# A change to a kernel

A Trainium2 kernel in raw Bass. Each change is traced through the code before it is run; then its result is given, and at the end why.

## The inputs

From the reference program:

~~~python
D_MODEL = 1024
BATCH = 1
SEQ = 1024
DEPTH = 1
GRID_W = 64
HEAD_DIM = 64
D_MIX = D_MODEL
A_HEADS = 8
A_KV_HEADS = 2
B_HEADS = 8
A_WIDTH = A_HEADS * HEAD_DIM
A_KV_WIDTH = A_KV_HEADS * HEAD_DIM
B_WIDTH = B_HEADS * HEAD_DIM
SPLITS = (A_WIDTH, A_KV_WIDTH, A_KV_WIDTH, A_WIDTH, B_WIDTH, B_WIDTH, B_WIDTH, B_WIDTH)
D_IN = sum(SPLITS)
Q_BLOCK = 128
AXIS_DIM = HEAD_DIM // 2
ROPE_PAIRS = AXIS_DIM // 2
ROPE_THETA = 10000.0
NA_KH = 8
NA_KW = 16
NA_COL_BLOCK = 16
NA_BAND = NA_COL_BLOCK + NA_KW
EPS = 1e-6
A_HEAD_DIM = 64
A_WIDTH_2 = A_HEADS * A_HEAD_DIM
DECAY_LORA = 64
ICLR_LORA = 64
DECAY_SCALE = 0.6065306597
GN_EPS = 64e-5
QK_NOPE_DIM = 64
QK_ROPE_DIM = 32
V_HEAD_DIM = 64
Q_LORA_RANK = 256
KV_LORA_RANK = 128
B_WIDTH_2 = B_HEADS * V_HEAD_DIM
NORM_EPS = 1e-6
N_BRANCHES = 2
SHIFT_COLS = 3 * A_WIDTH_2 + DECAY_LORA + ICLR_LORA
IN_COLS = SHIFT_COLS + A_WIDTH_2 + Q_LORA_RANK + KV_LORA_RANK + QK_ROPE_DIM + B_WIDTH_2 + N_BRANCHES * D_MODEL
def setup_inputs(seed=0):
    out = dict(first_inputs(seed))
    for name, value in second_inputs(seed + 1).items():
        if name != "x":
            out[name + "_2"] = value
    return out
def setup_inputs(seed=0):
    import zlib
    import numpy as np
    out = dict(_drawn_inputs(seed))
    spreads = {}
    factors = {'norm_gain': 8.0,
     'q_norm_a': 8.0,
     'k_norm_a': 8.0,
     'na_rpb': 8.0,
     'b_gate_2': 8.0,
     'k_k_2': 49.144,
     'gn_bias_2': 58.593,
     'g_q_2': 8.0,
     'g_kv_2': 7.947,
     'w0_2': 3.376,
     'w_decay_up_2': 6.012,
     'w_iclr_up_2': 2.888,
     'k_a_2': 8.0,
     'gn_gain_2': 8.0}
    for name, (base, spread) in spreads.items():
        noise = np.random.default_rng([zlib.crc32(name.encode()), seed]).standard_normal(out[name].shape)
        drawn = base * np.exp(spread * noise) if base else spread * noise
        out[name] = __import__('jax').numpy.asarray(drawn.astype(out[name].dtype))
    for name, factor in factors.items():
        out[name] = (out[name] * factor).astype(out[name].dtype)
    return out
~~~

## The kernel

This version passes the check below. Parts that the changes do not touch are left out, as marked.

~~~python
from contextlib import ExitStack
import numpy as np
import concourse.bass as bass
from concourse import mybir
F = mybir.dt.float32
R = mybir.dt.float32r
I32 = mybir.dt.int32
ALU = mybir.AluOpType
ACT = mybir.ActivationFunctionType
X = mybir.AxisListType.X
KB = 1024
T = 1024
# ... lines 13 to 17 left out
C_MD, C_MS, C_MI, C_MDT, C_MOT, C_I64, C_INV, C_ONE2 = 512, 576, 640, 704, 768, 832, 896, 912
# ... lines 19 to 29 left out
def constants():
# ... lines 31 to 34 left out
    same = (p[:, None] // 64) == (p[None, :] // 64)
# ... lines 36 to 41 left out
    c[:, C_MD:C_MD + 64] = (s < t) & blk
    c[:, C_MS:C_MS + 64] = s < t
    c[:, C_MI:C_MI + 64] = s <= t
    c[:, C_MDT:C_MDT + 64] = (t < s) & blk
    c[:, C_MOT:C_MOT + 64] = (t < s) & ~blk
# ... lines 47 to 54 left out
    ang = np.concatenate([ar, ar, ac, ac], 1).astype(np.float64)
    sign = np.where((np.arange(64) // 16) % 2 == 0, -1.0, 1.0)
    c[:, C_COS:C_COS + 512] = np.cos(ang).reshape(8, 128, 64).transpose(1, 0, 2).reshape(128, 512)
    c[:, C_SIN:C_SIN + 512] = (np.sin(ang) * sign).reshape(8, 128, 64).transpose(1, 0, 2).reshape(128, 512)
    c[:, C_RST:C_RST + 1024] = (np.arange(T) % 64 != 0)[None]
    return c.astype(np.float32)
class Event:
    tables_known = False
    def __init__(self, sem, engine=None, step=1):
        self.sem, self.engine, self.step, self.n, self.at = sem, engine, step, 0, {}
    def up(self, key):
        self.n += self.step
        self.mark(key)
        if self.engine is not None:
            self.engine.last = (self.sem, self.n)
        return self.step
# ... lines 71 to 73 left out
        self.at[key] = self.n
    def __getitem__(self, key):
        return self.sem, (self.at[key] if Event.tables_known else self.at.get(key, 0))
class Engine:
    def __init__(self):
        self.last, self.at = None, {}
    def end(self, phase):
        self.at[phase] = self.last
# ... lines 82 to 89 left out
class Waits:
    def __init__(self, engine):
        self.engine, self.seen = engine, {}
    def wait_ge(self, sem, value):
        if Event.tables_known and value and self.seen.get(id(sem), 0) < value:
            self.seen[id(sem)] = value
            self.engine.wait_ge(sem, value)
def bc(ap, dim, n):
    shape = list(ap.shape)
    shape.insert(dim, n)
    return ap.unsqueeze(dim).to_broadcast(shape)
def tile128(i):
    return slice(128 * i, 128 * i + 128)
def half512(half):
    return slice(512 * half, 512 * half + 512)
def build(nc, a, out):
    ctx = ExitStack()
    with ctx:
        EVENTS = []
        def event(name, engine=None, step=1):
# ... lines 110 to 118 left out
        PE, ACTE, DVE, POOL = Engine(), Engine(), Engine(), Engine()
        EVERY = (PE, ACTE, DVE, POOL)
        ps_all = ctx.enter_context(nc.psum_tensor("ps", [128, 4096], F))
        banks = [ps_all[:, 512 * i:512 * (i + 1)] for i in range(8)]
        ALL = tuple(range(8))
        HIGH = tuple(range(6))
# ... lines 125 to 130 stand in the diff
        WST = sb([128, 2048], F, RW)
        WHI = [sb([128, 2048], R, RW + (8 + 8 * i) * KB) for i in range(2)]
        WLO = [sb([128, 2048], R, RW + (24 + 8 * i) * KB) for i in range(2)]
# ... lines 134 to 184 left out
        TU, CU_, MP = 256, 4, 2
# ... lines 186 to 241 left out
        def mask(col, n):
            return bc(cst(col, 64), 1, n)
# ... lines 244 to 311 left out
        d_y = [landing(f"y{n}") for n in range(2)]
# ... lines 313 to 318 left out
        prep_mm, turn_tr, gram_mm, inv_mm, plan_mm, chain_mm, norm_mm, lat_tr = by(
# ... lines 320 to 322 left out
        qk_hi, v_out, g_out, dense_out, prep_a, inv_a, plan_a, norm_a, lat_a, merge_a = by(
# ... lines 324 to 326 left out
        qk_lo, mixed_v, resid_v, prep_v, gram_v, inv_v, plan_v, chain_v, norm2_v, lat_v, merge_v = by(
# ... lines 328 to 377 left out
        HEADS = ((512, 2), (0, 4), (256, 4))
# ... lines 379 to 412 left out
        STAGE_US, NAT_US, INV_US, CHAIN_US, NORM_US, LOAD_US, OFFSET = 0.94, 0.61, 0.57, 0.67, 0.54, 8, 18
# ... lines 414 to 490 left out
        def pe_program(e, w):
            held = [[] for _ in range(8)]
            rot = [0]
            def bank_at(key, b, *emptied):
                for ev, k in held[b]:
                    w.wait_ge(*ev[k])
                held[b] = list(emptied)
                where[key] = b
                return banks[b]
# ... lines 500 to 644 left out
            def band_scores(m):
# ... lines 646 to 650 left out
                for x, (q, k) in enumerate(((QH, KH), (QL, KH), (QH, KL))):
                    for s in range(2):
                        pr = slice(64 * s, 64 * s + 64)
# ... lines 654 to 732 left out
            def dense(il):
                for what, key, k in dense_walk(il, wt):
                    if what == "pause":
                        yield
                    elif what == "mm":
# ... lines 738 to 753 left out
                        if key[0] == "c":
                            i = 4 * key[2] + key[3]
                            dst = ps[:, 0:wplan[b][2]]
                            (lh, ll), (rh, rl) = (AH[:, k, tile128(i)], AL[:, k, tile128(i)]), (hi[:, k, :], lo[:, k, :])
                        else:
                            dst = ps
                            (lh, ll), (rh, rl) = ((hi[:, k, tile128(key[2])], lo[:, k, tile128(key[2])]),
                                                  (AH[:, k, half512(key[3])], AL[:, k, half512(key[3])]))
                        e.matmul(dst, lh, rh, start=k == 0, stop=False)
                        e.matmul(dst, lh, rl, start=False, stop=False)
                        m = e.matmul(dst, ll, rh, start=False, stop=k == 7)
                        if k == 7:
                            m.then_inc(dense_mm.sem, dense_mm.up(key))
            slot_turn = [0, 0]
            def unit(il, u):
# ... lines 769 to 771 left out
                AR, BK, BHN, KHN, VNN = S.AR, S.BK, S.BHN, S.KHN, S.VNN
                ARB, AKT, RKT = S.GM
                ND, NDT, NOT, B4, B6 = S.CH
                B3, B5 = S.NB[:, :, 0, :], S.NB[:, :, 1, :]
                ZA_, ZB_ = S.ZZ
                cols = slice(TU * h, TU * h + TU)
# ... lines 778 to 783 stand in the diff
                    for m in range(MP):
                        i = e.matmul(ps[:, 2 * m:2 * m + 2], sq[:, tile128(m)], cst(C_ONE2, 2), start=True, stop=True)
                    i.then_inc(prep_mm.sem, prep_mm.up((u, key)))
                def head_spread(key, emptied):
                    w.wait_ge(*prep_p[u, key, "spread"])
                    ps = mine((key, "spread"), emptied)
                    for m in range(MP):
# ... lines 791 to 796 left out
                for p0, name in ((0, "decay"), (64, "rate")):
                    ps = mine(name, (prep_a, (u, name)))
# ... lines 799 to 801 left out
                    m = e.matmul(ps[:, 0:TU], LW[p0:p0 + 64, tile128(j)], WA[p0:p0 + 64, cols], start=True, stop=True)
# ... lines 803 to 812 left out
                def turn(name, src, *ready):
                    ps = mine(("turn", name), (prep_a, (u, "turn", name)))
                    for r in ready:
                        w.wait_ge(*r)
                    for m in range(MP):
                        s = AR[:, 0, 2 * m:2 * m + 2, :].rearrange("p c t -> p (c t)") if name == "a" else src[:, tile128(m)]
# ... lines 819 to 821 left out
                turn("v", S.FV[:, 1:TU + 1], prep_v[u, "v1"])
# ... lines 823 to 826 left out
                ps = mine("bonus", (prep_v, (u, "bonus")))
                w.wait_ge(*prep_v[u, "bo"])
                m = e.matmul(ps[:, 0:TU], cst(C_BLK, 128), TM[:, :], start=True, stop=True)
                m.then_inc(prep_mm.sem, prep_mm.up((u, "bonus")))
                if u + 2 < NU:
# ... lines 832 to 850 stand in the diff
                    for x in range(CU_):
                        for q in range(2):
                            pq = slice(64 * q, 64 * q + 64)
                            i = e.matmul(ps[pq, 64 * x:64 * x + 64], lhs(pq, x), rhs(pq, x), start=True, stop=True)
# ... lines 855 to 865 stand in the diff
                w.wait_ge(*inv_a[u, "n2"])
                w.wait_ge(*inv_v[u, "n2t"])
                blocks("n4", whole(B4), whole(B3), (inv_a, (u, "n4")))
                blocks("n4t", whole(B3), whole(B4), (inv_v, (u, "n4t")))
                yield INV_US
                w.wait_ge(*prep_p[u, "d1"])
# ... lines 872 to 875 left out
                blocks("n8t", whole(ND), whole(NDT), (inv_a, (u, "n8t")))
                yield INV_US
                w.wait_ge(*inv_v[u, "d2"])
                blocks("d3", whole(NDT), whole(B6), (inv_v, (u, "d3")))
# ... lines 880 to 884 left out
                def full(key, lhs, rhs):
                    ps = mine(key, (inv_v, (u, key)))
# ... lines 887 to 892 stand in the diff
                w.wait_ge(*prep_a[u, "turn", "a"])
                full("z", S.BD, ZA_)
# ... lines 895 to 900 left out
                W_ = lambda x, pq, m: ZA_[pq, MP * x + m, 0:64]
                U_ = lambda x, pq, m: ZA_[pq, MP * x + m, 64:128]
                H_ = lambda buf: (lambda x, pq, m: buf[pq, m, 64 * x:64 * x + 64])
# ... lines 904 to 910 stand in the diff
                        for pairs in (((0, 0), (1, 1)), ((0, 1), (1, 0))):
                            for y, (l, r) in enumerate(terms):
                                for x, q in pairs:
                                    pq = slice(64 * q, 64 * q + 64)
                                    i = e.matmul(ps[q][64 * x:64 * x + 64, 64 * m:64 * m + 64], l(x, pq, m), r(x, pq, m),
                                                 start=y == 0, stop=y == len(terms) - 1)
                    i.then_inc(plan_mm.sem, plan_mm.up((u, name)))
                    yield INV_US
                il.need("z", j)
                while il.units < u:
                    yield 0
                yb = bank_at((u, "yb"), 3 * n + 2, (chain_v, (u, "y")))
                for c in range(CU_):
                    cur = c % 2
                    if c:
                        w.wait_ge(*chain_v[u, c - 1])
                    elif h:
# ... lines 928 to 934 stand in the diff
                        m = e.matmul(sp[64:128, 0:64], S.MTS[64:128, c, :], S2[64:128, cur, :], start=True, stop=True)
                        m.then_inc(chain_mm.sem, chain_mm.up((u, "state", c)))
                    e.matmul(yb[0:64, 64 * c:64 * c + 64], S2[0:64, cur, :], S.QSS[0:64, c, :], start=True, stop=True)
                    m = e.matmul(yb[64:128, 64 * c:64 * c + 64], S2[64:128, cur, :], S.QSS[64:128, c, :], start=True, stop=True)
                    m.then_inc(chain_mm.sem, chain_mm.up((u, "y", c)))
# ... lines 940 to 942 left out
                ps = mine("center", (norm2_v, (u, "yc")))
                w.wait_ge(*chain_v[u, "y"])
                m = e.matmul(ps[:, 0:TU], cst(C_BLKM, 128), S.YT[:, :], start=True, stop=True)
# ... lines 946 to 1033 left out
            def latent_value(x):
                n0, n1, i, c = m_pair(x)
                pts = [m_place(n)[3] for n in (n0, n1)]
                ob = bank_at(("ot", M_Z + x), 7, (attn_v, ("latent", x)))
                if i > 3:
                    w.wait_ge(*prob_lo[M_Z + n1, 0])
                w.wait_ge(*prob_hi[M_Z + n1, int(i > 3)])
# ... lines 1041 to 1093 left out
        def act_program(e, w):
# ... lines 1095 to 1126 left out
            def rope_squares(i, n):
                c0, heads = HEADS[n]
# ... lines 1129 to 1133 left out
            for n in range(3):
                wt.enter()
                c0 = (512, 0, 256)[n]
# ... lines 1137 to 1251 left out
            def band_turned(m):
                for s in range(2):
                    w.wait_ge(*prob_tr[m, s])
                    e.activation(PBN[m % 3][s][:, :], psum(("t", m, s))[:, 0:384], ACT.Copy).then_inc(prob_hi.sem, prob_hi.up((m, s)))
            def band_value(m):
# ... lines 1257 to 1259 left out
                e.activation(GTT[m % 2][:, :], psum(("ot", m))[:, 128:256], ACT.Copy).then_inc(value_t.sem, value_t.up(m))
            def mixed_part(i):
                w.wait_ge(*attn_v[15, "out"])
                w.wait_ge(*dense_mm["q", 3, 1])
                e.activation(AH[:, 0:4, tile128(i)], QKV[:, i, 0:512].rearrange("p (k c) -> p k c", c=128), ACT.Copy).then_inc(tile_hi.sem, tile_hi.up(("m", i)))
            def band_part(p, r):
                w.wait_ge(*attn_v[B_Z + 8 * p + 4 * r + 3, "out"])
                w.wait_ge(*dense_mm["q", 3, 1])
                e.activation(by_band(AH[:, 4 + p, half512(r)]), banded(MIXT[:, p, half512(r)]), ACT.Copy).then_inc(tile_hi.sem, tile_hi.up(("b", p, r)))
# ... lines 1269 to 1272 left out
            for p in range(4):
                wt.enter()
                for x, (what, half) in enumerate(QK):
                    wt.tick(24)
                    w.wait_ge(*dense_mm[what, p, half])
                    if what == "q":
                        e.activation(banded(QH[:, half512(half)]), by_band(psum(("band", what, p, half))), ACT.Copy).then_inc(
                            qk_hi.sem, qk_hi.up((what, p, half)))
                    else:
                        e.activation(KH[:, half512(half)], psum(("band", what, p, half)), ACT.Copy, scale=0.125).then_inc(qk_hi.sem, qk_hi.up((what, p, half)))
# ... lines 1283 to 1336 left out
            def dense(il):
                for what, key, k in dense_walk(il, wt):
                    if what == "pause":
                        yield
                    elif what == "out":
                        if key == ("c", 1, 0, 2):
                            for t, dst in enumerate((SINT, COST)):
                                w.wait_ge(*lat_v["angle", t])
                                e.activation(dst[:, :, :], dst[:, :, :], ACT.Sin).then_inc(lat_a.sem, lat_a.up(("sin", t)))
# ... lines 1346 to 1356 left out
                        e.activation(o, i, ACT.Copy).then_inc(dense_out.sem, dense_out.up(key))
            def unit(il, u):
# ... lines 1359 to 1361 left out
                ND, NDT, NOT, B4, B6 = S.CH
                B3 = S.NB[:, :, 0, :]
                ZA_ = S.ZZ[0]
                before = u - 2
                if u < 2:
                    for s in range(3):
# ... lines 1368 to 1375 stand in the diff
                    w.wait_ge(*prep_mm[u, name])
                    e.activation(dst[:, :], psum((u, name))[:, 0:TU], ACT.Sigmoid, bias=vec(bias, j)).then_inc(prep_a.sem, prep_a.up((u, name)))
# ... lines 1378 to 1392 left out
                def turn(name):
                    w.wait_ge(*turn_tr[u, name])
                    pv = psum((u, ("turn", name)))[:, 0:TU].rearrange("p (m c) -> p m c", c=128)
                    if name == "a":
                        e.activation(ZA_[:, 0:MP, 0:64], pv[:, :, 0:64], ACT.Copy)
                        e.activation(ZA_[:, MP:2 * MP, 0:64], pv[:, :, 64:128], ACT.Copy).then_inc(prep_a.sem, prep_a.up((u, "turn", "a")))
                    else:
                        e.activation({"b": S.BHN, "k": S.KHN, "v": S.VNN}[name][:, :, :], pv, ACT.Copy).then_inc(prep_a.sem, prep_a.up((u, "turn", name)))
# ... lines 1401 to 1412 left out
                def blocks_out(key, dst):
                    w.wait_ge(*inv_mm[u, key])
                    pv = psum((u, key))[:, 0:64 * CU_].rearrange("p (x c) -> p x c", x=CU_)
                    e.activation(dst, pv, ACT.Copy).then_inc(inv_a.sem, inv_a.up((u, key)))
# ... lines 1417 to 1422 left out
                w.wait_ge(*prep_p[u, "d1"])
                w.wait_ge(*inv_mm[u, "n4t"])
                blocks_out("n4", ND[:, :, :])
# ... lines 1426 to 1433 left out
                pv = psum((u, "f"))[:, 0:64 * CU_].rearrange("p (x c) -> p x c", x=CU_)
                for q in range(2):
                    pq = slice(64 * q, 64 * q + 64)
                    e.activation(S.BF[pq, :, 64 * q:64 * q + 64], pv[pq], ACT.Copy).then_inc(inv_a.sem, inv_a.up((u, "f", q)))
                yield INV_US
                for it in range(3):
                    yield INV_US
# ... lines 1441 to 1450 stand in the diff
                e.activation(S.ZAT[:, :], S.ZAT[:, :], ACT.Silu).then_inc(plan_a.sem, plan_a.up((u, "za")))
                while il.units < u:
# ... lines 1453 to 1460 left out
                e.activation(E1[:, :], S.YT[:, :], ACT.Square).then_inc(norm_a.sem, norm_a.up((u, "yc2")))
# ... lines 1462 to 1464 left out
            def late():
                for _ in range(LANDED):
                    yield
                for x in range(4):
                    w.wait_ge(*d_cn[x // 2]["all"])
                    two = slice(2 * x, 2 * x + 2)
# ... lines 1471 to 1486 left out
            for h in range(4):
                w.wait_ge(*prep_v["wa shift", h])
                e.activation(WA[0:64, TU * h:TU * h + TU], slots[h % 2].FR[0:64, 1:TU + 1], ACT.Tanh).then_inc(prep_a.sem, prep_a.up(("wa", h)))
# ... lines 1490 to 1500 left out
            def keys(j, half):
                w.wait_ge(*dense_mm["km", j, half])
                w.wait_ge(*lat_v["km", j, half])
                e.activation(KTM[0:64, 2 * j + 1, half512(half)], psum(("km", j, half))[64:128, :], ACT.Copy).then_inc(lat_a.sem, lat_a.up(("km", j, half)))
            for j, half in KEYS_FIRST:
                keys(j, half)
            def turn_queries(i):
                w.wait_ge(*lat_tr["qt", i, 1])
                e.activation(QTM[:, 4:8, tile128(i)], psum(("qt", i, 1))[0:96, :].rearrange("p (h c) -> p h c", c=128), ACT.Copy).then_inc(
                    lat_a.sem, lat_a.up(("qt", i, 1)))
            wt.enter()
            for i in range(NT):
                for g in range(2):
# ... lines 1514 to 1516 left out
                    e.activation(QN[i % 2][:, 384 * g:384 * g + 384], psum(("qn", i, g))[:, 0:384], ACT.Copy, scale=96.0 ** -0.5).then_inc(
# ... lines 1518 to 1528 left out
            def latent_products(tiles):
                for i in tiles:
                    w.wait_ge(*dense_mm["vn", i])
                    e.activation(VN[:, i, :], psum(("vn", i)), ACT.Copy, scale=0.5).then_inc(lat_a.sem, lat_a.up(("vn", i)))
            def split_outputs(k, half):
                w.wait_ge(*attn_v["latent", 8 * k + 7 - half])
                e.activation(YBH[:, k, half512(half)], ZT[:, k, half512(half)], ACT.Copy).then_inc(lat_a.sem, lat_a.up(("yb", k, half)))
            def spread_sums(x):
# ... lines 1537 to 1540 left out
                e.activation(RSB[x % 2].rearrange("p (s c) -> p s c", s=2), bc(RIN[:, c:c + 3:2], 2, 64), ACT.Copy).then_inc(lat_a.sem, lat_a.up(("sums", x)))
            for n in range(64 + 5):
                if m_valued(n + 1) is not None:
                    spread_sums(m_valued(n + 1))
                if 2 <= n < 66:
# ... lines 1546 to 1551 left out
                    e.activation(pt[:, 512 * half:wd], psum(("t", z, half))[:, 0:wd - 512 * half], ACT.Copy).then_inc(prob_hi.sem, prob_hi.up((z, half)))
# ... lines 1553 to 1606 left out
        def dve_program(e, w):
# ... lines 1608 to 1642 left out
            def rope(i, n):
                c0, heads = HEADS[n]
# ... lines 1645 to 1659 left out
            def rope_end(i, n):
                c0, heads = HEADS[n]
# ... lines 1662 to 1664 left out
                e.tensor_tensor(QKV[:, i, c0:c0 + wd], ROT[z][:, 0, 0:wd], ROT[z][:, 1, 0:wd], ALU.add).then_inc(rope_v.sem, rope_v.up(("done", i, n)))
# ... lines 1666 to 1736 left out
                e.reciprocal(RIN[:, c:c + 4], RSM[:, c:c + 4]).then_inc(attn_v.sem, attn_v.up((q, "sums")))
# ... lines 1738 to 1871 left out
            def residual(n, width, i):
                xs = XR[:, i, 256 * n:256 * n + width]
                w.wait_ge(*dense_mm["wo1", n + width // 256 - 1, i])
                w.wait_ge(*d_x[i]["residual"])
                e.tensor_tensor(xs, xs, psum(("wo1", n, i))[:, 0:width], ALU.add).then_inc(resid_v.sem, resid_v.up((n, i)))
# ... lines 1877 to 1916 left out
            e.tensor_tensor(ang, bc(VT[:, 0:8], 2, 16), bc(cst(C_INV, 16), 1, 8), ALU.mult).then_inc(*latent("ang"))
            for t, (dst, turn_, add) in enumerate(((SINT[:, :, :], 0.0, 0.0), (COST[:, :, :], 0.25, float(np.pi / 2)))):
# ... lines 1919 to 1925 left out
                e.scalar_tensor_tensor(out=f2(dst), in0=f2(yy), scalar=-c1, in1=f2(ang), op0=ALU.mult, op1=ALU.add).then_inc(*latent(("c1", t)))
                w.wait_ge(*lat_v["c1", t])
                e.scalar_tensor_tensor(out=f2(dst), in0=f2(yy), scalar=-c2, in1=f2(dst), op0=ALU.mult, op1=ALU.add).then_inc(*latent(("c2", t)))
                w.wait_ge(*lat_v["c2", t])
                e.scalar_tensor_tensor(out=f2(dst), in0=f2(yy), scalar=-c3, in1=f2(dst), op0=ALU.mult, op1=ALU.add).then_inc(*latent(("c3", t)))
                w.wait_ge(*lat_v["c3", t])
                e.tensor_scalar(dst, dst, add, None, ALU.add).then_inc(*latent(("added", t)))
                w.wait_ge(*lat_v["added", t])
                e.tensor_scalar(dst, dst, 3.1415925, -3.1415925, ALU.min, ALU.max).then_inc(*latent(("angle", t)))
            RA_, RB_ = RT[:, 0], RT[:, 1]
            def rotate(x4, cos, sin, key):
                w.wait_ge(*DVE.last)
                e.tensor_tensor(RA_, x4, bc(cos, 2, 2), ALU.mult).then_inc(*latent((key, "cos")))
# ... lines 1939 to 1941 left out
                e.tensor_tensor(x4[:, :, 0, :], RA_[:, :, 0, :], RB_[:, :, 0, :], ALU.subtract).then_inc(*latent((key, "first")))
# ... lines 1943 to 1949 left out
            def shifted(buf, tmp, mu, key):
                x = buf[:, 1:TU + 1]
                e.tensor_tensor(tmp[:, :], buf[:, 0:TU], x, ALU.subtract).then_inc(prep_v.sem, prep_v.up((key, "difference")))
# ... lines 1953 to 1958 left out
            def unit(il, u):
# ... lines 1960 to 1962 left out
                AR, BK, BON, YT, ZAT, DG, PCT = S.AR, S.BK, S.BON, S.YT, S.ZAT, S.DG, S.PCT
                ARB, AKT, RKT = S.GM
                ND, NDT, NOT, B4, B6 = S.CH
# ... lines 1966 to 1968 left out
                r_, k_, v_ = (b_[:, 1:TU + 1] for b_ in (S.FR, S.FK, S.FV))
# ... lines 1970 to 1975 left out
                def head_mean(key, c0, mul, add, floor):
                    w.wait_ge(*prep_mm[u, key])
                    if floor is None:
                        i = e.tensor_scalar(STAT[:, c0:c0 + CU_], psum((u, key))[:, 0:CU_], mul, add, ALU.mult, ALU.add)
                    else:
                        i = e.tensor_scalar(STAT[:, c0:c0 + CU_], psum((u, key))[:, 0:CU_], floor, None, ALU.max)
                    i.then_inc(norm2_v.sem, norm2_v.up((u, key, "mean")))
                before = u - 2
                if u < 2:
                    for s in range(3):
# ... lines 1986 to 1993 stand in the diff
                loaded(1)
                shifted(S.FK, TM, vec("mu", 4 + j), (u, "k1"))
# ... lines 1996 to 2000 left out
                e.tensor_tensor_scan(CU[:, :], RST[:, 0:TU], SG[:, :], 0.0, ALU.mult, ALU.add).then_inc(*did("cu"))
# ... lines 2002 to 2016 left out
                e.tensor_tensor(KK[:, :], KK[:, :], psum((u, ("kk", "spread")))[:, 0:TU], ALU.mult).then_inc(*did("kn"))
# ... lines 2018 to 2020 left out
                e.scalar_tensor_tensor(out=AR[:, 0], in0=ch3(KK[:, :]), scalar=-1.0, in1=ch3(E2[:, :]), op0=ALU.mult, op1=ALU.mult).then_inc(*did("a0"))
# ... lines 2022 to 2030 left out
                e.tensor_tensor(BK[:, :, 1, :], ch3(k_), ch3(E3[:, :]), ALU.mult).then_inc(*did("b1"))
                w.wait_ge(*prep_v[u, "b"])
                e.tensor_tensor(BK[:, :, 0, :], ch3(TM[:, :]), ch3(E3[:, :]), ALU.mult).then_inc(*did("b0"))
# ... lines 2034 to 2036 left out
                e.tensor_tensor(ch3(CU[:, :]), BK[:, :, 0, :], bc(PCT[:, :], 2, 64), ALU.mult).then_inc(*did("bh"))
                e.tensor_tensor(ch3(SG[:, :]), BK[:, :, 1, :], bc(PCT[:, :], 2, 64), ALU.mult).then_inc(*did("kh"))
# ... lines 2039 to 2041 left out
                e.tensor_tensor(BON[:, :], v_, psum((u, "bonus"))[:, 0:TU], ALU.mult).then_inc(*did("bonus"))
                if u + 2 < NU:
                    for s in range(3):
                        il.need("f", 4 * s + (u + 2) // 4)
                yield NAT_US
# ... lines 2047 to 2067 stand in the diff
                def wide(key):
                    w.wait_ge(*inv_mm[u, key])
                    return psum((u, key))[:, 0:128 * CU_].rearrange("p (x c) -> p x c", x=CU_)
# ... lines 2071 to 2073 left out
                e.tensor_copy(NDT[:, :, :], block("n4t")).then_inc(inv_v.sem, inv_v.up((u, "n4t")))
                yield INV_US
                w.wait_ge(*prep_p[u, "d1"])
# ... lines 2077 to 2084 left out
                pv = block("d4")
                for q in range(2):
                    pq = slice(64 * q, 64 * q + 64)
                    e.tensor_tensor(BD[pq, :, 64 * q:64 * q + 64], pv[pq], B5[pq], ALU.add).then_inc(inv_v.sem, inv_v.up((u, "d4", q)))
# ... lines 2089 to 2092 left out
                    w.wait_ge(*inv_v[u, "z"])
                    e.tensor_tensor(ZA_[:, :, :], wide(f"z{it}"), ZB_[:, :, :], ALU.add).then_inc(inv_v.sem, inv_v.up((u, f"z{it}")))
                    yield INV_US
# ... lines 2096 to 2109 stand in the diff
                    yield 0
# ... lines 2111 to 2117 stand in the diff
                            w.wait_ge(*chain_mm[u - 1, "y", CU_ - 1])
                        e.tensor_tensor(S2[:, (c + 1) % 2, :], psum((u, "sp", c))[:, 0:64], S.GS[:, c, :], ALU.add).then_inc(
# ... lines 2120 to 2132 stand in the diff
                w.wait_ge(*chain_v[u, "y"])
                e.tensor_tensor(YT[:, :], YT[:, :], psum((u, "center"))[:, 0:TU], ALU.subtract).then_inc(*normal("yc"))
                yield NORM_US
# ... lines 2136 to 2140 left out
                e.tensor_tensor(YT[:, :], YT[:, :], psum((u, ("gn", "spread")))[:, 0:TU], ALU.mult).then_inc(*normal("scaled"))
                w.wait_ge(*norm2_v[u, "scaled"])
                e.tensor_scalar(YT[:, :], YT[:, :], vec("gn_gain", j), vec("gn_bias", j), ALU.mult, ALU.add).then_inc(*normal("gained"))
                w.wait_ge(*norm2_v[u, "gained"])
                e.tensor_tensor(YT[:, :], YT[:, :], BON[:, :], ALU.add).then_inc(*normal("bonus"))
                yield NORM_US
                w.wait_ge(*plan_a[u, "za"])
                w.wait_ge(*norm2_v[u, "bonus"])
                e.tensor_tensor(YT[:, :], YT[:, :], ZAT[:, :], ALU.mult).then_inc(*normal("gated"))
                yield NORM_US
            def late():
# ... lines 2152 to 2163 left out
                for s, width in ((0, 256), (1, 128)):
                    e.tensor_scalar(s_ms[:, s, :], s_in[:, s, :], 1.0 / width, 1e-6, ALU.mult, ALU.add).then_inc(*latent(("ms", s)))
# ... lines 2166 to 2184 left out
            for h in range(4):
# ... lines 2186 to 2193 left out
                e.tensor_copy(WA[64:128, TU * h:TU * h + TU], S.FR[64:128, 1:TU + 1]).then_inc(prep_v.sem, prep_v.up(("wa", h)))
# ... lines 2195 to 2237 left out
            def latent_sums(x):
                n0, n1, _, _ = m_pair(x)
                c = (M_Z + n0) % 16
                w.wait_ge(*prob[M_Z + n1])
# ... lines 2242 to 2273 left out
            e.tensor_tensor(YBL[:, 3, half512(0)], ZT[:, 3, half512(0)], YBH[:, 3, half512(0)].bitcast(F), ALU.subtract).then_inc(*latent(("yb", 3, 0)))
# ... lines 2275 to 2339 left out
        def pool_program(e, w):
# ... lines 2341 to 2361 left out
            def rope(i, n):
                c0, heads = HEADS[n]
# ... lines 2364 to 2369 left out
            def turn_table(what, m):
                g = GT[:, 64:128] if what == "k" else GT[:, 0:64]
                w.wait_ge(*(d_kg["all"] if what == "k" else gain_v["q"]))
                if m == 0:
                    w.wait_ge(*d_cos["all"])
                    e.tensor_tensor(TURNS[what][0][:, :, :], COS[:, :, :], bc(g, 1, 8), ALU.mult).then_inc(rope_p.sem, rope_p.up(("cos", what)))
                else:
                    w.wait_ge(*d_sin["all"])
                    for f in range(2):
                        for x in range(2):
                            o = slice(32 * x + 16 * f, 32 * x + 16 * f + 16)
                            s = 32 * x + 16 * (1 - f)
                            e.tensor_tensor(TURNS[what][1][:, :, o], SIN[:, :, o], bc(g[:, s:s + 16], 1, 8), ALU.mult).then_inc(
# ... lines 2383 to 2465 left out
            def first_columns(n, u):
                if u % 4 == 0:
                    unit_inputs_free(w, n, u)
                    for b_ in (slots[n].FR, slots[n].FK):
                        e.memset(b_[:, 0:1], 0.0)
                    e.memset(slots[n].FV[:, 0:1], 0.0).then_inc(zero_p.sem, zero_p.up((u, "previous")))
            def unit(il, u):
# ... lines 2473 to 2475 left out
                ND = S.CH[0]
                r_ = S.FR[:, 1:TU + 1]
                before = u - 2
                def did(name):
                    return prep_p.sem, prep_p.up((u, name))
                def spread(key, c0, spread_before):
                    w.wait_ge(*norm2_v[u, key, "mean"])
                    power(STAT[:, c0 + 8:c0 + 8 + CU_], STAT[:, c0:c0 + CU_], CU_, (u, key))
# ... lines 2484 to 2486 left out
                    e.tensor_copy(S.HX[:, :, :], bc(STAT[:, c0 + 8:c0 + 8 + CU_], 2, 64)).then_inc(prep_p.sem, prep_p.up((u, key, "spread")))
                if u < 2:
                    for s in range(3):
                        il.need("f", 4 * s + j)
# ... lines 2491 to 2498 stand in the diff
                spread("kk", 256 + 64 * n, (before, "gn", "spread") if before >= 0 else None)
                yield STAGE_US
                w.wait_ge(*prep_a[u, "e1"])
                w.wait_ge(*prep_v[u, "r1"])
                e.tensor_tensor(S.AR[:, 1], ch3(r_), ch3(E1[:, :]), ALU.mult).then_inc(*did("a1"))
# ... lines 2504 to 2507 left out
                e.tensor_tensor(S.DG[:, :, :], mask(C_I64, CU_), bc(S.PCT[:, :], 2, 64), ALU.mult).then_inc(*did("dg"))
# ... lines 2509 to 2513 left out
                        il.need("f", 4 * s + (u + 2) // 4)
                    first_columns(n, u + 2)
# ... lines 2516 to 2522 stand in the diff
                for _ in range(8):
                    yield INV_US
# ... lines 2525 to 2531 left out
                if h == 0:
                    if u:
                        w.wait_ge(*chain_v[u - 1, CU_ - 2])
                        w.wait_ge(*chain_mm[u - 1, "y", CU_ - 1])
# ... lines 2536 to 2580 left out
            for k in range(4):
                for half in (1, 0) if k < 3 else (1,):
                    w.wait_ge(*lat_a["yb", k, half])
                    e.tensor_tensor(YBL[:, k, half512(half)], ZT[:, k, half512(half)], YBH[:, k, half512(half)].bitcast(F), ALU.subtract).then_inc(
                        lat_p.sem, lat_p.up(("yb", k, half)))
# ... lines 2586 to 2601 left out
        def sp_program(e, w):
            def fetch(b):
                src, kt, width = wplan[b]
# ... lines 2605 to 2623 left out
            def tile_load(dst, src, i, key):
                e.dma_start(dst, src).then_inc(d_x[i].sem, d_x[i].up(key))
# ... lines 2626 to 2948 left out
~~~

## The check

Each version is built for the chip and then run in the instruction-level simulator with its race detector on. The run must end, and the outputs must be finite and agree with the reference within bounds. A version can fail by a data race, a semaphore race, a deadlock, NaN or inf, wrong values, a read of memory that it has not written, or a refusal by the build. The simulator fills memory that was never written with NaN and refuses most reads of bytes that still belong to an earlier tile.

## Change 1, to the kernel above

~~~diff
--- before.py
+++ after.py
@@ -125,6 +125,9 @@
         where = {}
         def psum(key):
             return banks[where.get(key, 0)]
+        def psum_two(key, first, width):
+            lower = where.get(key(0), 0)
+            return ps_all[:, :].rearrange("p (b c) -> p b c", c=512)[:, lower:lower + 2, first:first + width]
         RA, RW, RC, RS, W0 = 0, 64 * KB, 104 * KB, 108 * KB, 114 * KB
         AH = sb([128, 8, T], R, RA)
         AL = sb([128, 8, T], R, RA + 32 * KB)
@@ -778,6 +781,9 @@
                 def mine(key, *emptied):
                     slot_turn[n] += 1
                     return bank_at((u, key), 3 * n + slot_turn[n] % 3, *emptied)
+                def mine_two(key, emptied):
+                    slot_turn[n] += 2 + (slot_turn[n] % 3 == 1)
+                    return [bank_at((u, (key, x)), 3 * n + slot_turn[n] % 3 - 1 + x, emptied) for x in range(2)]
                 def head_sums(sq, ready, key):
                     ps = mine(key, (norm2_v, (u, key, "mean")))
                     w.wait_ge(*ready)
@@ -832,19 +838,20 @@
                     for s in range(3):
                         il.need("f", 4 * s + (u + 2) // 4)
                 yield NAT_US
-                def grams(key, width, left, right, done):
-                    ps = [mine((key, x), (gram_v, (u, done, x))) for x in range(2)]
+                def grams(key, ps, c0, width, left, right):
                     w.wait_ge(*prep_p[u, "a1"])
                     w.wait_ge(*prep_v[u, "b0"])
                     for m in range(MP):
                         for x, q in ((0, 0), (1, 1), (0, 1), (1, 0)):
                             pr = slice(64 * x, 64 * x + 64)
-                            i = e.matmul(ps[x][64 * q:64 * q + 64, width * m:width * m + width], left(pr, 2 * m + q), right(pr, 2 * m + q), start=True, stop=True)
+                            o = slice(c0 + width * m, c0 + width * m + width)
+                            i = e.matmul(ps[x][64 * q:64 * q + 64, o], left(pr, 2 * m + q), right(pr, 2 * m + q), start=True, stop=True)
                     i.then_inc(gram_mm.sem, gram_mm.up((u, key)))
-                for s, done in ((0, "arb"), (1, "rkt")):
-                    grams(s, 128, lambda pr, c: BK[pr, c, s, :], lambda pr, c: AR[pr, :, c, :], done)
+                for s, done in ((0, "not"), (1, "rkt")):
+                    ps = mine_two(("gram", s), (gram_v, (u, done)))
                     if s == 0:
-                        grams("t", 64, lambda pr, c: AR[pr, 0, c, :], lambda pr, c: BK[pr, c, 0, :], "not")
+                        grams("t", ps, 256, 64, lambda pr, c: AR[pr, 0, c, :], lambda pr, c: BK[pr, c, 0, :])
+                    grams(s, ps, 0, 128, lambda pr, c: BK[pr, c, s, :], lambda pr, c: AR[pr, :, c, :])
                     yield INV_US
                 def blocks(key, lhs, rhs, *emptied):
                     ps = mine(key, *emptied)
@@ -855,11 +862,11 @@
                     i.then_inc(inv_mm.sem, inv_mm.up((u, key)))
                 def whole(buf):
                     return lambda pq, x: buf[pq, x]
-                w.wait_ge(*gram_v[u, "not", 1])
+                w.wait_ge(*gram_v[u, "ndt"])
                 blocks("n2", whole(NDT), whole(ND), (inv_a, (u, "n2")))
                 blocks("n2t", whole(ND), whole(NDT), (inv_v, (u, "n2t")))
                 yield INV_US
-                w.wait_ge(*gram_v[u, "rkt", 1])
+                w.wait_ge(*gram_v[u, "rkt"])
                 w.wait_ge(*prep_a[u, "turn", "v"])
                 blocks("x", whole(AKT), lambda pq, x: VNN[pq, x % MP, 64 * (x // MP):64 * (x // MP) + 64], (inv_a, (u, "x")))
                 yield INV_US
@@ -887,6 +894,7 @@
                     for x in range(CU_):
                         i = e.matmul(ps[:, tile128(x)], lhs[:, x, :], rhs[:, x, :], start=True, stop=True)
                     i.then_inc(inv_mm.sem, inv_mm.up((u, key)))
+                w.wait_ge(*gram_v[u, "not"])
                 w.wait_ge(*inv_v[u, "d4", 1])
                 blocks("f", whole(NOT), lambda pq, x: S.BD[pq, x, pq], (inv_a, (u, "f", 1)))
                 w.wait_ge(*inv_a[u, "x"])
@@ -904,7 +912,7 @@
                 G_ = lambda buf: (lambda x, pq, m: buf[pq, MP * x + m, :])
                 for name, terms, emptier in (("mt", [(W_, H_(BHN))], plan_v), ("g", [(H_(BHN), U_), (H_(KHN), H_(VNN))], plan_a),
                                              ("q", [(W_, G_(ARB))], plan_v), ("y", [(U_, G_(ARB)), (H_(VNN), G_(RKT))], plan_a)):
-                    ps = [mine((name, q), (emptier, (u, name, q))) for q in range(2)]
+                    ps = mine_two(name, (emptier, (u, name)))
                     w.wait_ge(*inv_v[u, "z2"])
                     w.wait_ge(*prep_a[u, "turn", "k"])
                     for m in range(MP):
@@ -928,7 +936,7 @@
                         w.wait_ge(*chain_v[u - 1, CU_ - 1])
                     else:
                         w.wait_ge(*prep_p[u, "state"])
-                    w.wait_ge(*plan_v[u, "q", 1])
+                    w.wait_ge(*plan_v[u, "q"])
                     if not (h == 3 and c == CU_ - 1):
                         sp = bank_at((u, "sp", c), 3 * n + c % 2, (chain_v, (u, c)))
                         e.matmul(sp[0:64, 0:64], S.MTS[0:64, c, :], S2[0:64, cur, :], start=True, stop=True)
@@ -1368,8 +1376,8 @@
                         il.need("f", 4 * s + j)
                 if before >= 0:
                     w.wait_ge(*norm2_v[before, "gated"])
-                    w.wait_ge(*plan_a[before, "y", 1])
-                    w.wait_ge(*plan_v[before, "q", 1])
+                    w.wait_ge(*plan_a[before, "y"])
+                    w.wait_ge(*plan_v[before, "q"])
                     w.wait_ge(*chain_mm[before, "y", CU_ - 1])
                 w.wait_ge(*vec_v["vec"])
                 for name, dst, bias in (("decay", SG, "w0"), ("rate", AI, "a0")):
@@ -1441,10 +1449,8 @@
                 for name, dst in (("mt", None), ("g", S.GS), ("q", None), ("y", S.YL)):
                     if dst is not None:
                         w.wait_ge(*plan_mm[u, name])
-                        for q in range(2):
-                            pv = psum((u, (name, q)))[:, 0:64 * MP].rearrange("p (m c) -> p m c", c=64)
-                            o = dst[:, :, :].rearrange("p (m q) c -> p m q c", q=2)[:, :, q, :]
-                            e.activation(o, pv, ACT.Copy).then_inc(plan_a.sem, plan_a.up((u, name, q)))
+                        pv = psum_two(lambda q: (u, (name, q)), 0, 64 * MP).rearrange("p q (m c) -> p q m c", c=64)
+                        e.activation(dst[:, :, :].rearrange("p (m q) c -> p q m c", q=2), pv, ACT.Copy).then_inc(plan_a.sem, plan_a.up((u, name)))
                     yield INV_US
                 il.need("z", j)
                 w.wait_ge(*d_za[n][u])
@@ -1986,8 +1992,8 @@
                         il.need("f", 4 * s + j)
                 if before >= 0:
                     w.wait_ge(*norm2_v[before, "gated"])
-                    w.wait_ge(*plan_a[before, "y", 1])
-                    w.wait_ge(*plan_v[before, "q", 1])
+                    w.wait_ge(*plan_a[before, "y"])
+                    w.wait_ge(*plan_v[before, "q"])
                     w.wait_ge(*chain_mm[before, "y", CU_ - 1])
                 else:
                     w.wait_ge(*prep_v["wa", 3])
@@ -2047,21 +2053,21 @@
                 w.wait_ge(*prep_v[u, "bonus"])
                 w.wait_ge(*prep_p[u, "dg"])
                 w.wait_ge(*prep_a[u, "turn", "k"])
-                for s, d0, d1, n0, n1, k0 in ((0, ND, ARB, "nd", "arb", C_MD), (1, AKT, RKT, "akt", "rkt", C_MS)):
-                    w.wait_ge(*gram_mm[u, s])
-                    for x in range(2):
-                        gs = slice(MP * x, MP * x + MP)
-                        pv = psum((u, (s, x)))[:, 0:TU].rearrange("p (m s c) -> p m s c", s=2, c=64)
-                        e.tensor_tensor(d0[:, gs, :], pv[:, :, 0, :], mask(k0, MP), ALU.mult).then_inc(gram_v.sem, gram_v.up((u, n0, x)))
-                        e.tensor_tensor(d1[:, gs, :], pv[:, :, 1, :], mask(C_MI, MP), ALU.mult).then_inc(gram_v.sem, gram_v.up((u, n1, x)))
-                    if s == 0:
-                        w.wait_ge(*gram_mm[u, "t"])
-                        for x in range(2):
-                            gs = slice(MP * x, MP * x + MP)
-                            pv = psum((u, ("t", x)))[:, 0:64 * MP].rearrange("p (m c) -> p m c", c=64)
-                            e.tensor_tensor(NDT[:, gs, :], pv, mask(C_MDT, MP), ALU.mult).then_inc(gram_v.sem, gram_v.up((u, "ndt", x)))
-                            e.tensor_tensor(NOT[:, gs, :], pv, mask(C_MOT, MP), ALU.mult).then_inc(gram_v.sem, gram_v.up((u, "not", x)))
-                    yield INV_US
+                def gram(key, side, dst, k, name):
+                    w.wait_ge(*gram_mm[u, key])
+                    c0, width = (256, 64) if side is None else (0, 128)
+                    pv = psum_two(lambda x: (u, (("gram", key), x)), c0, MP * width).rearrange("p x (m c) -> p x m c", c=width)
+                    if side is not None:
+                        pv = pv[:, :, :, 64 * side:64 * side + 64]
+                    e.tensor_tensor(dst[:, :, :].rearrange("p (x m) c -> p x m c", x=2), pv, bc(mask(k, MP), 1, 2), ALU.mult).then_inc(gram_v.sem, gram_v.up((u, name)))
+                gram(0, 0, ND, C_MD, "nd")
+                gram(0, None, NDT, C_MDT, "ndt")
+                gram(0, 1, ARB, C_MI, "arb")
+                gram(0, None, NOT, C_MOT, "not")
+                yield INV_US
+                gram(1, 0, AKT, C_MS, "akt")
+                gram(1, 1, RKT, C_MI, "rkt")
+                yield INV_US
                 def block(key):
                     w.wait_ge(*inv_mm[u, key])
                     return psum((u, key))[:, 0:64 * CU_].rearrange("p (x c) -> p x c", x=CU_)
@@ -2096,14 +2102,10 @@
                 for name in ("mt", "g", "q", "y"):
                     if name in ("mt", "q"):
                         w.wait_ge(*plan_mm[u, name])
-                        for q in range(2):
-                            pv = psum((u, (name, q)))[:, 0:64 * MP].rearrange("p (m c) -> p m c", c=64)
-                            view = lambda b_: b_[:, :, :].rearrange("p (m q) c -> p m q c", q=2)[:, :, q, :]
-                            if name == "mt":
-                                e.tensor_tensor(view(S.MTS), pv, view(DG), ALU.add).then_inc(plan_v.sem, plan_v.up((u, name, q)))
-                            else:
-                                e.tensor_tensor(view(S.QSS), pv, AR[:, 1].rearrange("p (m q) c -> p m q c", q=2)[:, :, q, :], ALU.add).then_inc(
-                                    plan_v.sem, plan_v.up((u, name, q)))
+                        pv = psum_two(lambda q: (u, (name, q)), 0, 64 * MP).rearrange("p q (m c) -> p q m c", c=64)
+                        dst, other = (S.MTS[:, :, :], DG[:, :, :]) if name == "mt" else (S.QSS[:, :, :], AR[:, 1])
+                        dst, other = (b_.rearrange("p (m q) c -> p q m c", q=2) for b_ in (dst, other))
+                        e.tensor_tensor(dst, pv, other, ALU.add).then_inc(plan_v.sem, plan_v.up((u, name)))
                     yield INV_US
                 il.need("z", j)
                 while il.units < u:
@@ -2111,7 +2113,7 @@
                 for c in range(CU_):
                     if not (h == 3 and c == CU_ - 1):
                         w.wait_ge(*chain_mm[u, "state", c])
-                        w.wait_ge(*plan_a[u, "g", 1])
+                        w.wait_ge(*plan_a[u, "g"])
                         if c:
                             w.wait_ge(*chain_mm[u, "y", c - 1])
                         elif u:
@@ -2120,13 +2122,13 @@
                             chain_v.sem, chain_v.up((u, c)))
                     if c == CU_ - 1:
                         il.units += 1
+                        w.wait_ge(*chain_mm[u, "y", CU_ - 1])
+                        w.wait_ge(*plan_a[u, "y"])
+                        if before >= 0:
+                            w.wait_ge(*d_y[n][before])
+                        e.tensor_tensor(YT[:, :], psum((u, "yb"))[:, 0:TU], S.YL[:, :, :].rearrange("p c t -> p (c t)"), ALU.add).then_inc(
+                            chain_v.sem, chain_v.up((u, "y")))
                     yield CHAIN_US
-                w.wait_ge(*chain_mm[u, "y", CU_ - 1])
-                w.wait_ge(*plan_a[u, "y", 1])
-                if before >= 0:
-                    w.wait_ge(*d_y[n][before])
-                e.tensor_tensor(YT[:, :], psum((u, "yb"))[:, 0:TU], S.YL[:, :, :].rearrange("p c t -> p (c t)"), ALU.add).then_inc(
-                    chain_v.sem, chain_v.up((u, "y")))
                 def normal(key):
                     return norm2_v.sem, norm2_v.up((u, key))
                 w.wait_ge(*norm_mm[u, "center"])
@@ -2491,8 +2493,8 @@
                     first_columns(n, u)
                 if before >= 0:
                     w.wait_ge(*norm2_v[before, "gated"])
-                    w.wait_ge(*plan_a[before, "y", 1])
-                    w.wait_ge(*plan_v[before, "q", 1])
+                    w.wait_ge(*plan_a[before, "y"])
+                    w.wait_ge(*plan_v[before, "q"])
                     w.wait_ge(*chain_mm[before, "y", CU_ - 1])
                 yield STAGE_US
                 yield STAGE_US
@@ -2516,7 +2518,7 @@
                 yield NAT_US
                 yield INV_US
                 yield INV_US
-                w.wait_ge(*gram_v[u, "nd", 1])
+                w.wait_ge(*gram_v[u, "nd"])
                 w.wait_ge(*prep_v[u, "bonus"])
                 w.wait_ge(*prep_a[u, "turn", "k"])
                 e.tensor_tensor(S.NB[:, :, 1, :], ND[:, :, :], mask(C_I64, CU_), ALU.add).then_inc(*did("d1"))
~~~

### Trace

1. Hunks in order.
- `psum_two`: view of two adjacent banks of `ps_all`, [128, 2, width], from `where[key(0)]`.
- `mine_two`: advances `slot_turn[n]` by 2 or 3, claims two banks, one emptier each.
- PE `grams`: banks and column offset `c0` passed in; "t" shares the s=0 pair at columns 256..383 and is issued first; emptiers "not", "rkt".
- PE: wait before n2 becomes "ndt"; "rkt" loses its index; wait on "not" added before `blocks("f")`.
- PE plan: `mine_two(name, ...)`; wait `plan_v[u, "q"]`.
- ACT: keys renamed; g and y copies become one activation each.
- DVE: keys renamed; ten gram ops become six; mt and q become one op each; the `YT` add moves into trip c=3.
- POOL: keys renamed; `gram_v[u, "nd"]`.

2. Bank arithmetic. Let t = `slot_turn[n] % 3` on entry. t=0: +2, residue 2, banks 3n+1, 3n+2. t=1: +3, residue 1, banks 3n, 3n+1. t=2: +2, residue 1, banks 3n, 3n+1. The pair is always adjacent and inside 3n..3n+2, highest bank 5 for n=1. `psum_two` takes `lower = where[key(0)]`, the x=0 bank, so `lower:lower + 2` is the claimed pair. A key missing from `where` would give lower=0, also in range.

3. Keys. PE stores `(u, (("gram", s), x))`; DVE looks up `(u, (("gram", key), x))` with key 0 or 1. PE stores `(u, (name, x))` for the plan; ACT and DVE look up `(u, (name, q))`. All match. Every renamed event has a producer: `gram_v` nd, ndt, arb, not, akt, rkt; `plan_v` mt, q; `plan_a` g, y. Omitted lines cannot use the old indexed keys unseen, since a change there would show in the diff; whether they hold an unchanged old key is not shown.

4. Can PE overwrite a pair still being read? After a pair claim the residue is 1 or 2. From residue 1: gram 0 takes 3n, 3n+1; gram 1 finds t=1 and takes the same pair. `bank_at` runs `for ev, k in held[b]: w.wait_ge(*ev[k])`, here `gram_v[u, "not"]`, the last of the four DVE reads. From residue 2: gram 1 takes 3n, 3n+1, and 3n+1 holds the same "not" wait. The Trainium skill, "PSUM — Partial Sum Buffer", says VectorE and ScalarE queues are strict FIFO and attached increments fire on completion, so "not" covers nd, ndt, arb; "rkt" covers akt. Plan: mt, g, q, y each wait on the single reader of the prior pair. Then `yb` on 3n+2 and `sp` on 3n, 3n+1 pass through `bank_at`; `sp` waits `plan_a[u, "y"]`.

5. Can DVE read while PE writes the same bank? All four reads of gram 0 wait `gram_mm[u, 0]`. PE issues "t" (8 matmuls, own increment) and then s=0 (8 matmuls, increment on the last). The Trainium skill, "TensorE: Matmul & The Clock Gate", states that matmuls complete in program order, so that wait covers "t" too. Had the order stayed s=0 first, "t" would be uncovered; the diff puts `grams("t", ...)` first. The unwaited "t" increment only shifts counts held in the table.

6. Two products in one bank. Columns: s=0 writes 0..127 (m=0), 128..255 (m=1); "t" writes 256..319, 320..383; all under 512. Every matmul is `start=True, stop=True`. The PSUM page above says such a matmul clears bits, not data, so the "t" results survive the later s=0 writes, and nothing accumulates there. The same page warns against different row tiles writing one bank at once: `pr` follows x and the bank is `ps[x]`, so each bank sees one row tile in both products. In the plan, `pq` follows q and the bank is `ps[q]`; that loop is unchanged and the banks remain distinct.

7. Layout, gram. Old: `d0[:, MP*x + m, :]` from bank x, columns 128m + 64·side. New: `"p (x m) c -> p x m c"` with x=2 gives index 2x+m; `pv[:, x, m, 64*side:...]` is bank lower+x, column 128m+64·side. For side None: columns 256+64m. Mapping: ND side 0 with C_MD, ARB side 1 with C_MI, NDT and NOT from "t", AKT C_MS, RKT C_MI, as before. Mask: `mask(k, MP)` is [128, 2, 64], `bc(..., 1, 2)` gives [128, 2, 2, 64], matching.

8. Layout, plan. Old: `dst` index 2m+q from bank q, column 64m. New: `"p (m q) c -> p q m c"` gives element (q, m) at 2m+q; `pv` element (q, m) is bank lower+q, column 64m. Equal. `AR[:, 1]` is [128, 4, 64] and takes the same view.

9. Legality. Each op has one PSUM input, fp32, three free dims, bank step 512 elements within a `ps_all` row of 4096. The Trainium skill, "Advanced Engine Details and Errata", says trn2 allows one instruction to read several PSUM banks. All columns read were written in both banks on all 128 partitions: (x, q) covers four combinations, 64q..64q+63 in the grams and 64x..64x+63 in the plan.

10. Weakened wait before n2. Old "not",1 covered ND, NDT, NOT. New "ndt" is DVE's second op and covers ND and NDT, the operands of n2 and n2t. NOT is first read by `blocks("f", whole(NOT), ...)`, now behind `gram_v[u, "not"]`; moreover gram 1 already waited on "not" by step 4. ARB is covered by `gram_v[u, "rkt"]` before x. Banks for n2 and n2t come through `mine`; one on a gram 1 bank waits "rkt". POOL's d1 reads ND behind "nd", now a single write of all four slices.

11. Removed waits. DVE loses `gram_mm[u, "t"]`, replaced per step 5. The waits on bonus, dg and turn k above the grams stay. Neighbouring DVE gram ops write separate buffers. The mt and q ops write MTS and QSS; PE reads both behind `plan_v[u, "q"]`, issued after mt.

12. Deadlock from tighter bank reuse? Each new wait points at a reader whose own wait is on an earlier PE matmul of the same unit: gram 1 on "not" on `gram_mm[u, 0]`; g on `plan_v` mt on `plan_mm` mt; q on `plan_a` g; y on `plan_v` q. With two interleaved units, the reader sits at the stage before the waiting PE stage, and the yield counts are equal: two `INV_US` in the gram part on PE and DVE, four in the plan. The interleaver itself is left out, so cross-unit order cannot be run by hand.

13. Moved `YT` add. It now precedes the last `yield CHAIN_US`, after `il.units += 1`, with the same three waits and the same number of yields. `chain_mm[u, "y", 3]` is issued on PE in trip c=3, needing only `chain_v[u, 2]`, which DVE issued a trip earlier. `plan_a[u, "y"]` is earlier. `d_y[n][before]` concerns unit u−2, whose DVE work precedes this unit in the same slot; the DMA issue lines are left out. The `chain_v` order changes only against the other unit's increments, and all come from DVE in queue order with values read from the table. For h=3, c=3 the state add is skipped and the `YT` add still runs. PE's center waits `chain_v[u, "y"]` unchanged.

14. Weighing. No printed line yields a fault. The riskiest new access is the DVE read of "t" columns 256..383 in the bank pair shared with s=0; it is closed by `w.wait_ge(*gram_mm[u, key])` with "t" issued first, and reuse is closed by the emptier `(gram_v, (u, "not"))`. Residual doubt lies in the unseen interleaver and the two-bank operand. The forecast is a pass.

Verdict before the run: it passes the check (chance of passing: 82 in 100).

### Result

The version passed the check. It also gave the right result on a Trainium2 chip.

## Why change 1 passed

A near version failed with a data race:

~~~text
PsumBankConflict: PSUM bank conflict (core 0): PE WRITE(ps) and the earlier PE WRITE(ps) both use PSUM bank 1, partitions 64-95, and nothing orders them: the earlier instruction is PE instruction #5455 and engine PE is only synchronized with PE instructions through #5444. PSUM collision: two Tensor Engine matmuls from different row tiles (stationary operands at SBUF partitions 64 and 0, tiling mode 64x64) write the same PSUM bank quadrant (partitions 64-127 and 64-127) without ordering. The PE array runs different row tiles of one tiling mode concurrently; on trn2 this is NRT error 1004 (PSUM_COLLISION) at 4 or more fp32 columns per matmul and silently wrong sums at 1-2 columns.
[cut]
~~~

From that version to this one (the hunks that bear on the fault; 4 others are left out):

~~~diff
--- before.py
+++ after.py
@@ -128,4 +126,7 @@
         def psum(key):
             return banks[where.get(key, 0)]
+        def psum_two(key, first, width):
+            lower = where.get(key(0), 0)
+            return ps_all[:, :].rearrange("p (b c) -> p b c", c=512)[:, lower:lower + 2, first:first + width]
         RA, RW, RC, RS, W0 = 0, 64 * KB, 104 * KB, 108 * KB, 114 * KB
         AH = sb([128, 8, T], R, RA)
@@ -781,4 +782,7 @@
                     slot_turn[n] += 1
                     return bank_at((u, key), 3 * n + slot_turn[n] % 3, *emptied)
+                def mine_two(key, emptied):
+                    slot_turn[n] += 2 + (slot_turn[n] % 3 == 1)
+                    return [bank_at((u, (key, x)), 3 * n + slot_turn[n] % 3 - 1 + x, emptied) for x in range(2)]
                 def head_sums(sq, ready, key):
                     ps = mine(key, (norm2_v, (u, key, "mean")))
@@ -835,6 +839,5 @@
                         il.need("f", 4 * s + (u + 2) // 4)
                 yield NAT_US
-                def grams(key, width, left, right, done):
-                    ps = mine(key, (gram_v, (u, done)))
+                def grams(key, ps, c0, width, left, right):
                     w.wait_ge(*prep_p[u, "a1"])
                     w.wait_ge(*prep_v[u, "b0"])
@@ -842,11 +845,12 @@
                         for x, q in ((0, 0), (1, 1), (0, 1), (1, 0)):
                             pr = slice(64 * x, 64 * x + 64)
-                            c0 = width * (MP * x + m)
-                            i = e.matmul(ps[64 * q:64 * q + 64, c0:c0 + width], left(pr, 2 * m + q), right(pr, 2 * m + q), start=True, stop=True)
+                            o = slice(c0 + width * m, c0 + width * m + width)
+                            i = e.matmul(ps[x][64 * q:64 * q + 64, o], left(pr, 2 * m + q), right(pr, 2 * m + q), start=True, stop=True)
                     i.then_inc(gram_mm.sem, gram_mm.up((u, key)))
-                for s, done in ((0, "arb"), (1, "rkt")):
-                    grams(s, 128, lambda pr, c: BK[pr, c, s, :], lambda pr, c: AR[pr, :, c, :], done)
+                for s, done in ((0, "not"), (1, "rkt")):
+                    ps = mine_two(("gram", s), (gram_v, (u, done)))
                     if s == 0:
-                        grams("t", 64, lambda pr, c: AR[pr, 0, c, :], lambda pr, c: BK[pr, c, 0, :], "not")
+                        grams("t", ps, 256, 64, lambda pr, c: AR[pr, 0, c, :], lambda pr, c: BK[pr, c, 0, :])
+                    grams(s, ps, 0, 128, lambda pr, c: BK[pr, c, s, :], lambda pr, c: AR[pr, :, c, :])
                     yield INV_US
                 def blocks(key, lhs, rhs, *emptied):
@@ -909,5 +913,5 @@
                 for name, terms, emptier in (("mt", [(W_, H_(BHN))], plan_v), ("g", [(H_(BHN), U_), (H_(KHN), H_(VNN))], plan_a),
                                              ("q", [(W_, G_(ARB))], plan_v), ("y", [(U_, G_(ARB)), (H_(VNN), G_(RKT))], plan_a)):
-                    ps = mine(name, (emptier, (u, name)))
+                    ps = mine_two(name, (emptier, (u, name)))
                     w.wait_ge(*inv_v[u, "z2"])
                     w.wait_ge(*prep_a[u, "turn", "k"])
@@ -917,5 +921,5 @@
                                 for x, q in pairs:
                                     pq = slice(64 * q, 64 * q + 64)
-                                    i = e.matmul(ps[64 * x:64 * x + 64, tile64(2 * m + q)], l(x, pq, m), r(x, pq, m),
+                                    i = e.matmul(ps[q][64 * x:64 * x + 64, 64 * m:64 * m + 64], l(x, pq, m), r(x, pq, m),
                                                  start=y == 0, stop=y == len(terms) - 1)
                     i.then_inc(plan_mm.sem, plan_mm.up((u, name)))
~~~

The change evacuates two PSUM banks with one instruction (`psum_two`). The tempting shortcut is to put both halves in one bank. The deciding rule comes from the message and from the PSUM page cited in step 6: matmuls from different row tiles of one tiling mode must not write one bank quadrant unordered.

In `grams` the row tile is `pr`, set by x, and the output partitions are set by q. The near version had a single `ps = mine(key, ...)` and wrote `ps[64 * q:64 * q + 64, c0:c0 + width]`. Pair (1, 1) has its stationary operand at partition 64 and pair (0, 1) at partition 0. Both write partitions 64-127 of that bank back to back, with no wait between them. This matches the message and is likely the reported pair, since `grams` precedes the plan. The near plan loop had the same fault: (1, 1) and (1, 0) write partitions 64-127 from rows 64 and 0 (not run as a separate failure).

This version writes `ps[x][...]` in `grams` and `ps[q][...]` in the plan, so each bank of a pair sees one row tile. The "t" product shares the pair under the same `ps[x]`, at columns 256..383. `mine_two` keeps the pair adjacent, and `bank_at` waits for the pair's last reader before a bank is reused.

The trace in hindsight. Step 6 decided it: "`pr` follows x and the bank is `ps[x]`". Step 14 ranked the DVE read of "t" as riskiest, while the near run failed on the row-tile rule.

False steps:
- Step 1, "ten gram ops become six": the old count is 8 + 4 = twelve.
- Step 4, "mt, g, q, y each wait on ... the prior pair": only g, q and y do; mt follows single `mine` claims.
- Step 13, "needing only `chain_v[u, 2]`": that trip also waits on `plan_v[u, "q"]` and, except for h=3, on the `sp` bank's emptier, both earlier.

Steps 3, 12 and 13 rested on left-out lines. The pass and the chip run settle the interleaver order and the two-bank operand.

To carry over. When PSUM outputs of 64x64-tiled matmuls are repacked so that one instruction can evacuate them, list for each matmul the stationary operand's start partition, the bank and the output partitions. No two unordered matmuls from different row tiles of one tiling mode may share a bank quadrant.
